# A change to a kernel

A Trainium2 kernel in raw Bass. Each change is traced through the code before it is run; then its result is given, and at the end why.

## The inputs

From the reference program:

~~~python
D_MODEL = 1024
BATCH = 1
SEQ = 1024
DEPTH = 1
N_Q_HEADS = 8
N_KV_HEADS = 2
HEAD_DIM = 64
GQA_GROUP = N_Q_HEADS // N_KV_HEADS
ATTN_WIDTH = N_Q_HEADS * HEAD_DIM
KV_WIDTH = N_KV_HEADS * HEAD_DIM
WINDOW = 128
BLOCK = 128
N_BUCKETS = 32
MAX_DISTANCE = 128
POOL_WINDOWS = (2, 4, 8, 16)
N_POOL_GROUPS = len(POOL_WINDOWS)
POOL_WIDTH = D_MODEL // 2
POOL_GROUP_DIM = POOL_WIDTH // N_POOL_GROUPS
MIX_WIDTH = ATTN_WIDTH + POOL_WIDTH
IN_WIDTH = ATTN_WIDTH + 2 * KV_WIDTH + POOL_WIDTH
D_FF = 2816
MACARON_WEIGHT = 0.5
PLE_DIM = 256
EPS = 1e-6
NEG_INF = -1e30
kernel_name = "hybrid_swa_sink_pool_macaron_ple"
_drawn_inputs = setup_inputs
def setup_inputs(seed: int = 0) -> dict:
    key = jax.random.key(seed)
    ks = jax.random.split(key, 24)
    f32 = jnp.float32
    def nrm(k, shape, scale):
        return jax.random.normal(k, shape, f32) * scale
    def gain(k, shape):
        return 1.0 + 0.05 * jax.random.normal(k, shape, f32)
    L = DEPTH
    return {
        "x": nrm(ks[0], (BATCH, SEQ, D_MODEL), 1.0),
        "p": nrm(ks[1], (DEPTH, BATCH, SEQ, PLE_DIM), 1.0),
        "ffn1_norm": gain(ks[2], (L, D_MODEL)),
        "ffn1_w_gu": nrm(ks[3], (L, D_MODEL, 2 * D_FF), D_MODEL ** -0.5),
        "ffn1_w_down": nrm(ks[4], (L, D_FF, D_MODEL), D_FF ** -0.5),
        "mix_norm": gain(ks[5], (L, D_MODEL)),
        "w_in": nrm(ks[6], (L, D_MODEL, IN_WIDTH), D_MODEL ** -0.5),
        "q_norm": gain(ks[7], (L, HEAD_DIM)),
        "k_norm": gain(ks[8], (L, HEAD_DIM)),
        "rel_bias": nrm(ks[9], (N_BUCKETS, N_Q_HEADS), 0.5),
        "sinks": nrm(ks[10], (L, N_Q_HEADS), 1.0),
        "pool_w": nrm(ks[11], (L, N_POOL_GROUPS, POOL_GROUP_DIM, POOL_GROUP_DIM), POOL_GROUP_DIM ** -0.5),
        "pool_scale": gain(ks[12], (L, POOL_WIDTH)),
        "w_out": nrm(ks[13], (L, MIX_WIDTH, D_MODEL), MIX_WIDTH ** -0.5),
        "ffn2_norm": gain(ks[14], (L, D_MODEL)),
        "ffn2_w_gu": nrm(ks[15], (L, D_MODEL, 2 * D_FF), D_MODEL ** -0.5),
        "ffn2_w_down": nrm(ks[16], (L, D_FF, D_MODEL), D_FF ** -0.5),
        "ple_norm": gain(ks[17], (L, D_MODEL)),
        "ple_w_gate": nrm(ks[18], (L, D_MODEL, D_MODEL), D_MODEL ** -0.5),
        "ple_b_gate": nrm(ks[19], (L, D_MODEL), 0.02),
        "ple_w_proj": nrm(ks[20], (L, PLE_DIM, D_MODEL), PLE_DIM ** -0.5),
        "ple_post_norm": gain(ks[21], (L, D_MODEL)),
    }
def setup_inputs(seed=0):
    import zlib
    import numpy as np
    out = dict(_drawn_inputs(seed))
    spreads = {}
    factors = {'ffn1_norm': 2.8,
     'q_norm': 8.0,
     'k_norm': 8.0,
     'sinks': 178.351,
     'ffn2_norm': 3.611,
     'ple_norm': 25.298,
     'ple_b_gate': 62.304,
     'ple_post_norm': 9.432,
     'rel_bias': 3.211,
     'pool_scale': 4.248}
    for name, (base, spread) in spreads.items():
        noise = np.random.default_rng([zlib.crc32(name.encode()), seed]).standard_normal(out[name].shape)
        drawn = base * np.exp(spread * noise) if base else spread * noise
        out[name] = __import__('jax').numpy.asarray(drawn.astype(out[name].dtype))
    for name, factor in factors.items():
        out[name] = (out[name] * factor).astype(out[name].dtype)
    return out
~~~

## The kernel

This version passes the check below. Parts that the changes do not touch are left out, as marked.

~~~python
import math
from contextlib import ExitStack
import numpy as np
import concourse.bass as bass
from concourse import mybir
F32 = mybir.dt.float32
F32R = mybir.dt.float32r
ACT = mybir.ActivationFunctionType
ALU = mybir.AluOpType
P = 128
D_MODEL = 1024
SEQ = 1024
# ... lines 13 to 25 left out
KT = D_MODEL // P
KH = KT // 2
PT_TILES = PLE_DIM // P
HALF = SEQ // 2
NB = SEQ // P
HB = NB // 2
HPK = N_Q_HEADS // N_KV_HEADS
NG = len(POOL_WINDOWS)
HALO = max(POOL_WINDOWS)
FT = D_FF // P
FH = FT // 2
UNIT = KT * P
SKEW = 3 * P
C_G = {"ffn1": 0, "mix": 8, "ffn2": 16, "ple": 24, "post": 32}
C_BGATE, C_PSCALE, C_QN, C_KN, C_SINK, C_EPS, C_EPSQ = 40, 48, 52, 53, 54, 62, 63
N_SMALL = 64
C_GAIN = [C_G["ffn1"], C_G["mix"], C_G["ffn2"], C_G["ple"]]
K_ID, K_ONES, K_BLK, K_RC = 0, P, 2 * P, 3 * P
N_CONST = K_RC + NG * HALO
W_PROJ, W_IN, N_IN = 0, 2, 10
W_OUT = W_IN + N_IN
W_GATE = W_OUT + KT
# ... lines 48 to 50 left out
SLOTS = 4
LAG = 5
P1, P2, Q6, Q7, Q5, Q4, Q3 = range(7)
# ... lines 54 to 56 left out
QUADS = FT
# ... lines 58 to 67 left out
TR = 10
# ... lines 69 to 91 left out
TOK1_ORDER = [4, 5, 6, 7, 0, 1, 2, 3]
# ... lines 93 to 95 left out
NET = 8
# ... lines 97 to 162 left out
U_QUAD = (3, 4)
GQ = KT // 2
# ... lines 165 to 168 left out
GATE_UNITS = [("p", j) for j in range(GQ)] + [("a", j) for j in range(GQ)] + [("b", j) for j in range(GQ)]
GATE_UNITS += [("c", 0), ("c", 1)]
UNIT_PART = {P1: ("p", 0), P2: ("p", 1), Q6: ("a", 0), Q4: ("a", 1), Q7: ("b", 0), Q5: ("b", 1)}
def gate_part(s, j):
    if s == Q3:
        return GATE_UNITS.index(("c", j // 2)), j % 2
    kind, half = UNIT_PART[s]
    return GATE_UNITS.index((kind, j)), half
# ... lines 177 to 185 stand in the diff
GATE_S_AT = {x: i for i, x in enumerate(GATE_S)}
TOK1_POS = {k: i for i, k in enumerate(TOK1_ORDER)}
U_GATE0 = N_IN + KT
N_SPLIT = U_GATE0 + len(GATE_UNITS)
SPLITS = [list(range(U_GATE0)), list(range(U_GATE0, N_SPLIT))]
UNIT_LOADS = [1 if u < U_GATE0 else {"p": 1, "a": 2, "b": 3, "c": 2}[GATE_UNITS[u - U_GATE0][0]] for u in range(N_SPLIT)]
UNIT_SUMS = [0 if u < U_GATE0 else {"p": 0, "a": 3, "b": 2, "c": 0}[GATE_UNITS[u - U_GATE0][0]] for u in range(N_SPLIT)]
def unit_of(step):
    return dram_unit(step[2], step[3]) if step[0] == "win" else W_OUT + step[2]
def freed_table():
    kinds = {"e": 0, "act": 0, "lo": 0, "res": RES_FFN}
# ... lines 197 to 217 left out
def program(nc, xT, pT, units, gu, wd, poolw, small, const, onehot, rel, band_row, band, hl, e_dram, actc, wdc, x1, out):
    with ExitStack() as ctx:
# ... lines 220 to 223 left out
        def place(name, shape, at, dt=F32):
            assert base <= at and at + size_of(shape) <= limit, (name, at, limit)
            return nc.alloc_sbuf_tensor_at(name, list(shape), dt, offset=at)
        KB = 1024
        r0 = base
        s_at = r0 + 32 * KB
        r2 = s_at + 112 * KB
        extra_at = r2 + 64 * KB
# ... lines 232 to 241 left out
        x_sb = place("x_sb", (P, KT, SEQ), r0)
# ... lines 243 to 249 left out
        ab, bb, cb = s_at, s_at + 32 * KB, s_at + 64 * KB
        h_hi = [place(f"h_hi{a}", (P, KT, HALF), (ab, bb)[a], F32R) for a in (0, 1)]
        h_lo = [place(f"h_lo{a}", (P, KT, HALF), (ab, bb)[a] + 16 * KB, F32R) for a in (0, 1)]
# ... lines 253 to 276 left out
        hn_at = [cb + 44 * KB + 2 * KB * i for i in (0, 1)]
        hn = [place(f"hn{i}", (P, HALF), hn_at[i]) for i in (0, 1)]
        raw = [place(f"raw{i}", (P, 2 * UNIT), r2 + 8 * KB * i) for i in (0, 1)]
        def t_at(i):
            return r2 + 16 * KB + 4 * KB * i
        def t_slot(n):
            return (n + 2) % TR
        t_f = [place(f"t_f{i}", (P, 4 * P), t_at(i)) for i in range(TR)]
        t_lo = [place(f"t_lo{i}", (P, 4 * P), t_at(i), F32R) for i in range(TR)]
# ... lines 286 to 292 stand in the diff
        dn_lo = [place(f"dn_lo{i}", (P, 2 * HALF), ring_at[i], F32R) for i in range(RING)]
        dn_hi = [place(f"dn_hi{i}", (P, 2 * HALF), ring_at[i] + 4 * KB, F32R) for i in range(RING)]
        dp = [place(f"dp{d}", (P, HALF), t_at(8) + 2 * KB * d) for d in range(KH)]
        acc_at, rstd_at, g0_at = (r3, r3 + 4 * KB), (r3 + 2 * KB, r3 + 6 * KB), (r3 + 8 * KB, extra_at)
# ... lines 297 to 302 stand in the diff
        ub_at = r2 + 16 * KB
        ub = place("ub", (P, NG, UB), ub_at)
# ... lines 305 to 336 left out
        e_root = [place(f"e_root{a}", (P, HALF), bb + 2 * KB * a) for a in (0, 1)]
        hf = [place("h0_f", (P, KT, HALF), r2 + 40 * KB), place("h1_f", (P, KT, HALF), r2)]
        gs_hi = {Q7: place("gq7_hi", (P, KH, HALF), r2 + 16 * KB, F32R), Q6: place("gq6_hi", (P, KH, HALF), r2 + 32 * KB, F32R),
                 Q5: place("gq5_hi", (P, KH, HALF), ab, F32R), Q3: place("gq3_hi", (P, KH, HALF), ab + 8 * KB, F32R)}
        gs_lo = {Q7: place("gq7_lo", (P, KH, HALF), r2 + 24 * KB, F32R), Q6: place("gq6_lo", (P, KH, HALF), r2 + 56 * KB, F32R),
                 Q5: place("gq5_lo", (P, KH, HALF), ab + 16 * KB, F32R), Q3: place("gq3_lo", (P, KH, HALF), ab + 24 * KB, F32R)}
        def gs_source(s, kk):
# ... lines 344 to 357 stand in the diff
        ones = const_sb[:, K_ONES:K_ONES + P]
        blockones = const_sb[:, K_BLK:K_BLK + P]
        NEGM, SM, ES, DEN, RCP, MX = range(6)
        def col(c):
            return small_sb[:, c:c + 1]
        def tok(a):
            return slice(a * HALF, (a + 1) * HALF)
        def plain(ap):
            return ap.bitcast(F32)
# ... lines 367 to 392 left out
        def sem(name):
            return ctx.enter_context(nc.semaphore(name))
# ... lines 395 to 399 left out
        unit_in, unit_hi, unit_lo, unit_out = sem("unit_in"), sem("unit_hi"), sem("unit_lo"), sem("unit_out")
        w_in = [sem(f"w_in{i}") for i in range(SLOTS)]
# ... lines 402 to 406 left out
        rel_one, band_made, band_copied = sem("rel_one"), sem("band_made"), sem("band_copied")
        band_row_out, band_out = sem("band_row_out"), sem("band_out")
# ... lines 409 to 418 stand in the diff
        std_made, rstd_made = sem("std_made"), sem("rstd_made")
        h_normed, h_rounded, h_split = sem("h_normed"), sem("h_rounded"), sem("h_split")
# ... lines 421 to 425 left out
        act_made, act_mixed, act_out = sem("act_made"), sem("act_mixed"), sem("act_out")
# ... lines 427 to 440 left out
        y_made, y_out = sem("y_made"), sem("y_out")
        freed_sem = {"e": e_copied, "act": main_copied, "lo": pool_split, "res": res_added}
        def copied(step):
            kind, value = FREED[MAIN_AT[step]]
            assert kind == "act"
            return value
        def h_count(nrm, k):
            return KT * H_AT[nrm] + (TOK1_POS[k] if nrm == 7 else k) + 1
        def gate_count(s, j):
# ... lines 450 to 466 stand in the diff
            return (KT - 1) * nrm + i
        def gu_count(ph, q, s):
# ... lines 469 to 495 left out
        def dn_count(ph, j, k, d=KH - 1):
# ... lines 497 to 517 left out
        def _(sp):
            def unit_load(n):
# ... lines 520 to 529 left out
                sp.dma_start(plain(w_lo[s][:, :]), hl[mix_unit(n) - W_IN][:, UNIT:2 * UNIT]).then_inc(w_in[s], 16)
            def split_load(u):
                if u:
                    sp.wait_ge(unit_out, 32 * u)
                if u < U_GATE0:
                    sp.dma_start(unit_f[:, :], units[W_IN + u]).then_inc(unit_in, 16)
                    return
                kind, j = GATE_UNITS[u - U_GATE0]
                one, two = slice(0, UNIT // 2), slice(UNIT // 2, UNIT)
                first, second = units[W_GATE + 2 * j], units[W_GATE + 2 * j + 1]
                if kind == "p":
# ... lines 541 to 554 stand in the diff
                sp.dma_start(hl[u][:, UNIT:2 * UNIT], plain(unit_low[:, :])).then_inc(unit_out, 16)
            def mix_unit(n):
                return unit_of(MIXU[n - U_MIX]) if n < U_GATE else W_GATE + n - U_GATE
# ... lines 558 to 591 left out
            def e_piece(n):
# ... lines 593 to 603 left out
                sp.dma_start(e_part[d > 0][:, :], e_dram[a, :, d, :]).then_inc(e_back, 16)
            def e_parts(a):
                sp.wait_ge(e_added, (a + 1) * (KT - 1))
                sp.dma_start(e_dram[a, :, KT, :], e_part[0][:, :]).then_inc(e_parted, 16)
            def ffn(ph, first_units):
                for q in (0, 1):
                    sp.wait_ge(t_split, t_count(ph, 4 * q + 3))
# ... lines 611 to 618 stand in the diff
                    if q % 2 == 0:
                        act_store(ph, q // 2 - 1)
                    n = q - E_QUAD
                    if ph == 0 and n in (KT, 2 * KT):
# ... lines 623 to 629 stand in the diff
                        sp.dma_start(band, band_row.unsqueeze(1).to_broadcast([N_Q_HEADS, P, SKEW])).then_inc(band_out, 16)
                    if q == QUADS - 1:
                        ring_load(ph, 4)
                    if q + 3 < QUADS:
                        sp.wait_ge(t_split, t_count(ph, GU_AT[(q + 1, Q3)]))
                        quad_load(ph, q + 3)
                ring_load(ph, 5)
                for i in range(RING, STEPS):
                    if RING + 1 <= i <= RING + len(LAST):
                        last_store(ph, i - RING - 1)
                    if i == FH + 1:
# ... lines 641 to 643 left out
                        sp.wait_ge(act_made, (ph + 1) * 2 * QUADS)
# ... lines 645 to 647 left out
                    if ph == 0 and E_LOAD <= i < E_LOAD + 2:
# ... lines 649 to 651 left out
                        sp.dma_start(e_root[i - E_LOAD][:, :], e_dram[i - E_LOAD, :, KT, :]).then_inc(e_root_in, 16)
# ... lines 653 to 659 stand in the diff
                        if ph == 0:
                            sp.wait_ge(x_step, ph * XS + 3 * KH)
                            skewed = bass.AP(tensor=band.tensor, offset=P - 1,
# ... lines 663 to 682 stand in the diff
            def pj_load(i):
                s, c = pj_part(i)
                sp.dma_start(pj_raw[s][:, c], units[W_PROJ + s][:, c]).then_inc(pj_in[i], 16)
            for k in range(PT_TILES):
                sp.dma_start(p_raw[:, k, tok(0)], pT[k * P:(k + 1) * P, tok(0)]).then_inc(p_in[k], 16)
# ... lines 688 to 692 left out
            sp.dma_start(p_raw[:, :, tok(1)], pT[:, tok(1)].rearrange("(k p) t -> p k t", p=P)).then_inc(p_in[2], 16)
# ... lines 694 to 710 left out
            ffn(1, list(range(U_GATE, U_GATE + SLOTS)))
            def gate_load(m):
                sp.wait_ge(main_made, len(MAIN) + UNIT_READ[m - SLOTS])
                sp.dma_start(plain(w_hi[m % SLOTS][:, :]), hl[U_GATE0 + m][:, 0:UNIT]).then_inc(w_in[m % SLOTS], 16)
# ... lines 715 to 747 stand in the diff
            steps = [0]
# ... lines 749 to 752 left out
            def pool_input(a, g):
# ... lines 754 to 763 left out
                if a == 0:
                    first, c = slice(HALO, 2 * HALO), K_RC + g * HALO
# ... lines 766 to 795 left out
            for step in PLAN:
                if step[0] == "prep":
                    pool_input(*step[1:])
                elif step[0] == "win" and step[2] in ("k", "q") and QKS_AT[step[1:]] < N_PARTS:
# ... lines 800 to 802 left out
                    pool.tensor_tensor(qs_lo[j % 2][:, :], qb[j % 2][:, :], plain(qs_hi[j % 2][:, :]),
# ... lines 804 to 833 stand in the diff
                pe.matmul(ps, whi, vhi, start=first, stop=False, skip_group_check=onto)
# ... lines 835 to 851 left out
            def norm_sum(nrm):
                pe.wait_ge(squares_added, acc_count(nrm, KT - 1))
                if nrm in (3, 7):
                    pe.wait_ge(res_added, res_base(nrm // 4) + RES_FFN)
                if nrm not in (2, 6, 7):
                    wait_sum_bank(("norm", nrm))
                pe.matmul(norm_bank(nrm)[:, :], ones, acc[nrm % 2][:, :], start=True, stop=True).then_inc(sum_made, 1)
# ... lines 859 to 873 left out
            def wait_first_bank(ph, q, u, a):
# ... lines 875 to 888 left out
                if b == 7:
                    pe.wait_ge(std_made, 4 * ph + 2)
            def first_product(ph, n):
# ... lines 892 to 894 left out
                for k in range(KT):
# ... lines 896 to 898 left out
                    pe.wait_ge(s_split, s_count(ph, "h", a, k))
# ... lines 900 to 905 stand in the diff
                    pe.wait_ge(g0_made, conv_gate_count(ph, 0, q - 2) if q < 4 else g0_count(ph, q - 2))
                elif s == P2:
                    pe.wait_ge(p1_copied, q_count(ph, q))
                elif s == Q6:
                    if q < 4:
                        pe.wait_ge(act_made, conv_act_count(ph, 0, q - 2))
# ... lines 912 to 943 left out
            def down(ph):
                for i in range(STEPS):
# ... lines 946 to 976 left out
                    if i == J[Q7] * FH + 3:
                        norm_sum(4 * ph + 2)
                    if ph == 0 and i == E_SUM:
                        e_sums(0)
                        e_sums(1)
# ... lines 982 to 989 stand in the diff
            pe.wait_ge(warm_set, 1)
# ... lines 991 to 1027 left out
            for step in PLAN:
# ... lines 1029 to 1105 left out
                elif kind == "wout":
                    n, m, a = MAIN_AT[step], MIXU_AT[step], step[1]
                    pe.wait_ge(attn_split, NB * (a + 1))
                    if a and step[2] < 2:
                        terms(main_bank[n % 2], m % SLOTS, a, range(HPK), start=False).then_inc(main_made, 1)
# ... lines 1111 to 1114 left out
                    eight(main_bank[n % 2], m % SLOTS, a).then_inc(main_made, 1)
            ffn(1)
            def gate_operand(s, kk):
                if s in (P1, P2):
# ... lines 1119 to 1125 stand in the diff
                    pe.wait_ge(x_step, xs_q7(1, j))
                elif s == P2:
                    pe.wait_ge(main_copied, gate_copied(j))
                elif s == Q4:
                    pe.wait_ge(std_made, 8)
                elif s == Q6:
# ... lines 1132 to 1158 left out
        def _(act):
            def square(nrm, i, src):
# ... lines 1161 to 1167 left out
                else:
                    act.wait_ge(squares_added, acc_count(nrm, i - 2))
                act.activation(dst[:, :], src, ACT.Square).then_inc(square_made, 1)
            def std(nrm):
                act.wait_ge(sum_made, nrm + 1)
                if nrm in (4, 5):
                    act.wait_ge(h_normed, h_count(nrm - 2, KT - 1))
                elif nrm >= 2:
                    act.wait_ge(s_made, (nrm // 4 + 1) * N_MADE)
                act.activation(rstd[nrm % 2][:, :], norm_bank(nrm)[:, :], ACT.Sqrt, bias=col(C_EPS),
# ... lines 1178 to 1184 stand in the diff
                    act.wait_ge(gu_made, ph * NGU + FIRST)
                elif what == ("h", 1, 0) and ph == 0:
                    for i in range(NET):
                        act.wait_ge(e_moved[i], 16 * (2 * KT // NET))
                act.activation(operand("hi", what), source(what), ACT.Copy).then_inc(s_rounded, 1)
            def round_first(ph, n):
                q, b = n // 4, n % 4
                act.wait_ge(gu_in[q % 2], 16 * (ph * QUADS // 2 + q // 2 + 1))
                act.activation(t_hi[t_slot(n)][:, :], weight_block(q, b), ACT.Copy).then_inc(t_rounded, 1)
# ... lines 1194 to 1364 left out
            for step in PLAN:
# ... lines 1366 to 1408 left out
                elif kind == "scores":
                    u = step[1]
                    off = P if u < 2 else 0
                    for pair in (0, 1):
                        two = slice(2 * pair, 2 * pair + 2)
# ... lines 1414 to 1437 left out
                elif kind == "wout":
# ... lines 1439 to 1441 left out
                    act.dma_start(x1[d * P:(d + 1) * P, tok(a)], x_sb[:, d, tok(a)]).then_inc(x1_out[a], 16)
# ... lines 1443 to 1445 left out
            def gate_copy(j):
                act.wait_ge(main_made, gate_count(P1, j))
                act.activation(gp[j][:, :], gate_bank(P1, j)[:, :], ACT.Copy).then_inc(main_copied, 1)
            def gate_sigmoid(n):
# ... lines 1450 to 1457 stand in the diff
                act.activation(gate_sig(n)[:, :], src, ACT.Sigmoid,
# ... lines 1459 to 1487 stand in the diff
        @block.vector
        def _(dve):
# ... lines 1490 to 1500 left out
            def reciprocal(nrm):
                r = rstd[nrm % 2][:, :]
                dve.wait_ge(std_made, nrm + 1)
                dve.reciprocal(r, r).then_inc(rstd_made, 1)
                dve.wait_ge(rstd_made, nrm + 1)
            def norm_tile(nrm, k):
                if nrm < 6 and h_count(nrm, k) > 2:
                    dve.wait_ge(h_split, h_count(nrm, k) - 2)
                g = C_GAIN[nrm // 2] + k
                dve.scalar_tensor_tensor(hn_of(nrm, k), x_sb[:, k, tok(nrm % 2)], col(g), rstd[nrm % 2][:, :],
# ... lines 1511 to 1518 stand in the diff
                if k:
                    split_tile(nrm, k - 1)
            def make_h(ph, a, k):
                x = x_sb[:, k, tok(a)]
                if ph and k == 0:
                    dve.wait_ge(x1_out[a], 16 * KT)
                dve.scalar_tensor_tensor(x, x, col(C_GAIN[2 * ph] + k), rstd[a][:, :], ALU.mult, ALU.mult).then_inc(s_made, 1)
            def split_s(ph, *what):
                dve.wait_ge(s_rounded, s_count(ph, *what))
                dve.tensor_tensor(operand("lo", what), source(what), plain(operand("hi", what)), ALU.subtract).then_inc(s_split, 1)
# ... lines 1529 to 1533 left out
            def add_t(ph, q, i):
# ... lines 1535 to 1541 left out
                one, two = [(weight_block(q, B11), weight_block(q, B12)), (tile[Q5], weight_block(q, B22)),
# ... lines 1543 to 1654 left out
            def quad(ph, q):
# ... lines 1656 to 1669 left out
                if q > 2:
# ... lines 1671 to 1678 stand in the diff
                    make_c22(ph, q)
# ... lines 1680 to 1684 left out
                    split_t(ph, *x)
# ... lines 1686 to 1691 stand in the diff
                if 0 <= q - U_QUAD[ph] < len(SPLITS[ph]):
                    split_unit(SPLITS[ph][q - U_QUAD[ph]])
# ... lines 1694 to 1698 left out
            def ring_split(ph, i):
                slot = i % RING
                dve.wait_ge(dn_rounded, ph * STEPS + i + 1)
                dve.tensor_tensor(dn_lo[slot][:, :], d_f[slot][:, :], plain(dn_hi[slot][:, :]), ALU.subtract).then_inc(dn_split, 1)
            def half_add(x, term, sign=1.0):
                return dve.scalar_tensor_tensor(x, term, sign * MACARON_WEIGHT, x, ALU.mult, ALU.add)
            def sum_unit(u):
                if not UNIT_SUMS[u]:
                    return
                dve.wait_ge(unit_in, unit_loaded(u))
                one, two = slice(0, UNIT // 2), slice(UNIT // 2, UNIT)
                f0, f1, g0_, g1_ = unit_f[:, one], unit_f[:, two], unit_g[:, one], unit_g[:, two]
                steps_of = {"a": [(f0, g0_), (f0, g1_), (f1, f0)], "b": [(f1, f0), (f0, g0_)]}
                for i, (to, term) in enumerate(steps_of[GATE_UNITS[u - U_GATE0][0]]):
                    if i:
                        dve.wait_ge(unit_summed, sum(UNIT_SUMS[:u]) + i)
                    dve.tensor_tensor(to, to, term, ALU.add).then_inc(unit_summed, 1)
# ... lines 1716 to 1721 stand in the diff
            def down(ph):
                na, nb, r = 4 * ph + 2, 4 * ph + 3, res_base(ph)
                def out_tile(a, h, d):
                    return x_sb[:, h * KH + d, tok(a)]
                def post_p2(d):
                    dve.wait_ge(dn_made, dn_count(ph, J[P2], FH - 1, d))
                    dve.wait_ge(x_back[0], 16 * KH * (ph + 1))
                    half_add(out_tile(0, 0, d), bank2_of(P2, d)[:, :]).then_inc(res_added, 1)
# ... lines 1730 to 1757 left out
                def post_q4(d):
                    dve.wait_ge(dn_made, dn_count(ph, J[Q4], FH - 1, d))
                    dve.wait_ge(x_step, xs_q7(ph, d))
                    half_add(out_tile(1, 0, d), bank2_of(Q4, d)[:, :]).then_inc(res_added, 1)
# ... lines 1762 to 1767 stand in the diff
                                post_p2(d)
                        elif 5 <= e < 5 + KH - 1:
                            accumulate(na, e - 4)
                    elif j == J[Q5]:
# ... lines 1772 to 1842 left out
                    split_first(0, k + 3)
# ... lines 1844 to 1850 stand in the diff
                    nrm = step[1]
# ... lines 1852 to 1868 left out
                elif kind == "scores":
# ... lines 1870 to 1872 left out
                    for pair in (0, 1):
# ... lines 1874 to 1878 left out
                        two, c = slice(2 * pair, 2 * pair + 2), C_SINK + u % 2 * HPK + 2 * pair
# ... lines 1880 to 1882 left out
                    for pair in (0, 1):
                        two = slice(2 * pair, 2 * pair + 2)
# ... lines 1885 to 1901 left out
                elif kind == "wout":
# ... lines 1903 to 1905 left out
                    dve.wait_ge(main_made, n + 1)
                    x = x_sb[:, d, tok(a)]
                    dve.tensor_tensor(x, x, main_bank[n % 2][:, :], ALU.add).then_inc(res_added, 1)
# ... lines 1909 to 1911 left out
            for i in range(sum(T_EARLY), sum(T_EARLY) + T_GAP):
                split_first(1, T_ITEMS[i])
# ... lines 1914 to 1927 stand in the diff
                    dve.tensor_tensor(gs_lo[s][:, kk, :], gs_source(s, kk), plain(gs_hi[s][:, kk, :]),
                                      ALU.subtract).then_inc(h_split, 1)
            def gate_w2(j):
                dve.wait_ge(main_made, gate_count(Q6, j))
                dve.tensor_tensor(gp[j][:, :], gate_bank(Q6, j)[:, :], gp[j][:, :], ALU.subtract).then_inc(gate_mixed, 1)
            def gate_w3(j):
                dve.wait_ge(main_made, gate_count(Q7, j))
                dve.wait_ge(gate_mixed, mixed_count("w2", j))
                dve.tensor_tensor(gw[j][:, :], gate_bank(Q7, j)[:, :], gp[j][:, :], ALU.add).then_inc(gate_mixed, 1)
# ... lines 1937 to 1944 stand in the diff
                dve.tensor_tensor(gw[j][:, :], gate_bank(Q5, j)[:, :], gw[j][:, :], ALU.add).then_inc(gate_mixed, 1)
            def gate_c12(j):
                dve.wait_ge(main_made, gate_count(Q3, j))
                dve.tensor_tensor(gp[j][:, :], gate_bank(Q3, j)[:, :], gp[j][:, :], ALU.add).then_inc(gate_mixed, 1)
            reciprocal(7)
            for i, k in enumerate(TOK1_ORDER):
# ... lines 1951 to 1981 stand in the diff
                    gated_out(GQ + j - 1)
                gate_c21(j)
            for j in range(GQ):
                gate_c22(j)
                gated_out(2 * GQ + j - 1)
            for j in range(GQ):
# ... lines 1988 to 1990 left out
def build(nc, xT, pT, units, gu, wd, poolw, small, const, onehot, rel, out):
# ... lines 1992 to 1994 left out
    e_dram = nc.dram_tensor("e_dram", (2, P, KT + 1, HALF), F32, kind="Internal").ap()
# ... lines 1996 to 2027 left out
def kernel(x, p, ffn1_norm, ffn1_w_gu, ffn1_w_down, mix_norm, w_in, q_norm, k_norm,
# ... lines 2029 to 2040 left out
    units = np.concatenate([proj, pack_square(w_in), pack_square(w_out), pack_square(np.asarray(ple_w_gate)[0])])
# ... lines 2042 to 2065 left out
~~~

## The check

Each version is built for the chip and then run in the instruction-level simulator with its race detector on. The run must end, and the outputs must be finite and agree with the reference within bounds. A version can fail by a data race, a semaphore race, a deadlock, NaN or inf, wrong values, a read of memory that it has not written, or a refusal by the build. The simulator fills memory that was never written with NaN and refuses most reads of bytes that still belong to an earlier tile.

## Change 1, to the kernel above

~~~diff
--- before.py
+++ after.py
@@ -177,9 +177,10 @@
 UNIT_READ = [max(n for n, x in enumerate(GATE_SEQ) if gate_part(*x)[0] == m) + 1 for m in range(len(GATE_UNITS))]
 GATE_OUT = [(0, 2 * j) for j in range(GQ)] + [(1, 2 * j) for j in range(GQ)]
 GATE_OUT += [(1, 2 * j + 1) for j in range(GQ)] + [(0, 2 * j + 1) for j in range(GQ)]
-E_RING = 6
-POOL_OUTS = 3 * GQ
-GATE_S = [(s, kk) for s in (Q6, Q7, Q5, Q3) for kk in range(KH)]
+E_FIRST = 28
+E_SCALE = [30, 31, 32] + list(range(46, 55)) + list(range(59, 63))
+assert len(E_SCALE) == 2 * KT
+GATE_S = [(s, kk) for s in (Q6, Q5, Q7, Q3) for kk in range(KH)]
 MIX_SEQ = [("w2", j) for j in range(GQ)] + [(x, j) for j in range(GQ) for x in ("w3", "c21")]
 MIX_SEQ += [(x, j) for x in ("c22", "c12") for j in range(GQ)]
 MIX_AT = {x: i for i, x in enumerate(MIX_SEQ)}
@@ -286,7 +287,6 @@
         t_hi = [place(f"t_hi{i}", (P, 4 * P), t_at(i) + 2 * KB, F32R) for i in range(TR)]
         unit_f = place("unit_f", (P, UNIT), t_at(TR + 1))
         unit_rounded = place("unit_rounded", (P, UNIT), t_at(TR), F32R)
-        unit_g = place("unit_g", (P, UNIT), t_at(TR))
         unit_low = place("unit_low", (P, UNIT), t_at(TR + 1), F32R)
         ring_at = [r2, r2 + 8 * KB, t_at(10), t_at(0), t_at(2), t_at(4)]
         d_f = [place(f"d_f{i}", (P, 2 * HALF), ring_at[i]) for i in range(RING)]
@@ -297,6 +297,7 @@
         acc = [place(f"acc{a}", (P, HALF), acc_at[a]) for a in (0, 1)]
         rstd = [place(f"rstd{a}", (P, HALF), rstd_at[a]) for a in (0, 1)]
         p1 = [place("p1_0", (P, HALF), acc_at[0]), place("p1_1", (P, HALF), rstd_at[0])]
+        unit_g = place("unit_g", (P, UNIT), acc_at[1])
         g0 = [place(f"g0_{i}", (P, HALF), g0_at[i]) for i in (0, 1)]
         UB = HALO + HALF
         q_sb = place("q_sb", (P, HPK, SEQ), r2)
@@ -344,14 +345,20 @@
             return {Q7: hf[0][:, kk, :], Q6: hf[1][:, KH + kk, :], Q5: hf[1][:, kk, :], Q3: hf[0][:, KH + kk, :]}[s]
         gp = [place(f"gp{j}", (P, HALF), cb + 32 * KB + 2 * KB * j) for j in range(GQ)]
         gw = [place(f"gw{j}", (P, HALF), r2 + 40 * KB + 2 * KB * j) for j in range(GQ)]
-        e_at = [hn_at[0], hn_at[1], rstd_at[0], cb + 40 * KB, acc_at[1], rstd_at[1]]
-        eg = [place(f"eg{i}", (P, HALF), e_at[i]) for i in range(E_RING)]
-        re_sb = [place("re0", (P, HALF), extra_at), place("re1", (P, HALF), cb + 42 * KB)]
-        sig = [place("sig0", (P, HALF), g0_at[0]), place("sig1", (P, HALF), acc_at[0])]
+        h1g_hi = place("h1g_hi", (P, KH, HALF), r2 + 16 * KB, F32R)
+        h1g_lo = place("h1g_lo", (P, KH, HALF), r2 + 24 * KB, F32R)
+        eg = place("eg", (P, 2 * KT, HALF), bb)
+        re_sb = [place(f"re{a}", (P, HALF), hn_at[a]) for a in (0, 1)]
+        sig_at = [g0_at[0], acc_at[0], hn_at[0], hn_at[1]]
+        sig = [place(f"sig{i}", (P, HALF), sig_at[i]) for i in range(GQ)]
         def gate_bank(s, j):
             return bank[j if s == Q4 else KH + j]
         def gate_sig(n):
-            return sig[n % 2] if n < 2 * GQ else (gw if n < 3 * GQ else gp)[n % GQ]
+            return sig[n % GQ] if n < 2 * GQ else (gw if n < 3 * GQ else gp)[n % GQ]
+        def rounded_of(nrm, k):
+            return h1g_hi[:, k - KH, :] if nrm == 7 else h_hi[nrm % 2][:, k, :]
+        def low_of(nrm, k):
+            return h1g_lo[:, k - KH, :] if nrm == 7 else h_lo[nrm % 2][:, k, :]
         def hn_of(nrm, k):
             return hf[nrm - 6][:, k, :] if nrm >= 6 else hn[k % 2][:, :]
         ident = const_sb[:, K_ID:K_ID + P]
@@ -409,10 +416,9 @@
         bias_in = sem("bias_in")
         e_copied = sem("e_copied")
         e_moved = [sem(f"e_moved{i}") for i in range(NET)]
-        re_moved = [sem(f"re_moved{a}") for a in (0, 1)]
+        re_out = [sem(f"re_out{a}") for a in (0, 1)]
         gate_gated, gate_mixed, e_scaled = sem("gate_gated"), sem("gate_mixed"), sem("e_scaled")
-        gq76_made, gq53_made = sem("gq76_made"), sem("gq53_made")
-        y_pool, unit_summed = sem("y_pool"), sem("unit_summed")
+        gs_made, unit_summed = sem("gs_made"), sem("unit_summed")
         re_in = [sem(f"re_in{a}") for a in (0, 1)]
         main_made, main_copied, sig_made = sem("main_made"), sem("main_copied"), sem("sig_made")
         square_made, squares_added, sum_made = sem("square_made"), sem("squares_added"), sem("sum_made")
@@ -450,17 +456,14 @@
             return len(MAIN) + GATE_AT[(s, j)] + 1
         def gate_copied(j):
             return sum(kind == "act" for kind, _ in FREED) + j + 1
+        def gs_made_count(s, kk):
+            return KH * (Q7, Q5, Q6, Q3).index(s) + kk + 1
         def gs_count(s, kk):
             return h_count(7, TOK1_ORDER[KH - 1]) + GATE_S_AT[(s, kk)] + 1
         def mixed_count(what, j):
             return MIX_AT[(what, j)] + 1
         def unit_loaded(u):
             return 16 * sum(UNIT_LOADS[:u + 1])
-        def wait_out(engine, n):
-            if n < POOL_OUTS:
-                engine.wait_ge(y_pool, n + 1)
-            else:
-                engine.wait_ge(y_made, n - POOL_OUTS + 1)
         def sq_count(nrm, i):
             return KT * nrm + i + 1
         def acc_count(nrm, i):
@@ -541,14 +544,23 @@
                     sp.dma_start(unit_f[:, :], first).then_inc(unit_in, 16)
                 elif kind == "a":
                     sp.dma_start(unit_f[:, :], first).then_inc(unit_in, 16)
-                    sp.dma_start(unit_g[:, :], second).then_inc(unit_in, 16)
                 elif kind == "b":
                     sp.dma_start(unit_f[:, one], second[:, one]).then_inc(unit_in, 16)
                     sp.dma_start(unit_f[:, two], first[:, one]).then_inc(unit_in, 16)
-                    sp.dma_start(unit_g[:, one], second[:, two]).then_inc(unit_in, 16)
                 else:
                     for i, part in enumerate((one, two)):
                         sp.dma_start(unit_f[:, part], units[W_GATE + 4 * j + 2 * i + 1][:, two]).then_inc(unit_in, 16)
+            def split_extra(u):
+                if not UNIT_SUMS[u]:
+                    return
+                kind, j = GATE_UNITS[u - U_GATE0]
+                second = units[W_GATE + 2 * j + 1]
+                if sum(UNIT_SUMS[:u]):
+                    sp.wait_ge(unit_summed, sum(UNIT_SUMS[:u]))
+                if kind == "a":
+                    sp.dma_start(unit_g[:, :], second).then_inc(unit_in, 16)
+                else:
+                    sp.dma_start(unit_g[:, 0:UNIT // 2], second[:, UNIT // 2:UNIT]).then_inc(unit_in, 16)
             def split_store(u):
                 sp.wait_ge(unit_lo, u + 1)
                 sp.dma_start(hl[u][:, 0:UNIT], plain(unit_rounded[:, :])).then_inc(unit_out, 16)
@@ -611,8 +623,12 @@
                     quad_load(ph, q + 2)
                 for q in range(1, QUADS):
                     u = q - U_QUAD[ph]
+                    if 0 <= u < len(SPLITS[ph]):
+                        split_extra(SPLITS[ph][u])
                     if 0 < u <= len(SPLITS[ph]):
                         split_store(SPLITS[ph][u - 1])
+                    if ph and 0 <= u < len(SPLITS[ph]):
+                        split_load(SPLITS[ph][u])
                     if q == QUADS - 1:
                         for i in range(4):
                             ring_load(ph, i)
@@ -623,7 +639,7 @@
                         e_parts(n // KT - 1)
                     if ph == 0 and 0 <= n < 2 * KT:
                         e_piece(n)
-                    if 0 <= u < len(SPLITS[ph]):
+                    if ph == 0 and 0 <= u < len(SPLITS[ph]):
                         split_load(SPLITS[ph][u])
                     if ph == 0 and q == BAND_QUAD:
                         sp.wait_ge(band_row_out, 16)
@@ -653,7 +669,7 @@
                     if ph == 0 and i == E_STORE:
                         sp.wait_ge(e_rstd, 2)
                         for a in (0, 1):
-                            sp.dma_start(e_dram[a, :, KT, :], e_root[a][:, :]).then_inc(re_moved[a], 16)
+                            sp.dma_start(e_dram[a, :, KT, :], e_root[a][:, :]).then_inc(re_out[a], 16)
                     if i >= FH + 4 and (i - FH - 4) % 4 == 0 and first_units:
                         unit_load(first_units.pop(0))
                     if i == 4 * FH:
@@ -663,20 +679,16 @@
                                              ap=[[SKEW - 1, P], [P * SKEW, N_Q_HEADS], [1, 2 * P]])
                             sp.wait_ge(band_out, 16)
                             sp.dma_start(bias[:, :, :], skewed).then_inc(bias_in, 16)
-                        else:
-                            for j in range(NET):
-                                sp.wait_ge(e_moved[j], 16 * (2 * KT // NET))
-                            for a in (0, 1):
-                                sp.wait_ge(re_moved[a], 16)
-                            sp.wait_ge(act_made, 4 * QUADS)
-                            sp.dma_start(re_sb[0][:, :], e_dram[0, :, KT, :]).then_inc(re_in[0], 16)
-                    if ph == 1 and 4 * FH < i <= 4 * FH + 2:
-                        e_load(i - 4 * FH - 1)
-            def e_load(n):
-                a, d = GATE_OUT[n]
-                if n >= E_RING:
-                    wait_out(sp, n - E_RING)
-                sp.dma_start(eg[n % E_RING][:, :], e_dram[a, :, d, :]).then_inc(e_moved[n % E_RING], 16)
+                    if ph == 1 and i == E_FIRST - 1:
+                        for j in range(NET):
+                            sp.wait_ge(e_moved[j], 16 * (2 * KT // NET))
+                        for a in (0, 1):
+                            sp.wait_ge(re_out[a], 16)
+                            sp.dma_start(re_sb[a][:, :], e_dram[a, :, KT, :]).then_inc(re_in[a], 16)
+                    if ph == 1 and E_FIRST <= i < E_FIRST + 2 * KT:
+                        n = i - E_FIRST
+                        a, d = GATE_OUT[n]
+                        sp.dma_start(eg[:, n, :], e_dram[a, :, d, :]).then_inc(e_moved[n % NET], 16)
             def x_load(k, rows, a, i):
                 sp.dma_start(x_sb[:, k:k + rows, tok(a)],
                              xT[k * P:(k + rows) * P, tok(a)].rearrange("(k p) t -> p k t", p=P)).then_inc(x_in[i], 16)
@@ -715,33 +727,20 @@
                 sp.dma_start(plain(w_lo[m % SLOTS][:, :]), hl[U_GATE0 + m][:, UNIT:2 * UNIT]).then_inc(w_in[m % SLOTS], 16)
             def store(n):
                 a, d = GATE_OUT[n]
-                wait_out(sp, n)
+                sp.wait_ge(y_made, n + 1)
                 sp.dma_start(out[d * P:(d + 1) * P, tok(a)], x_sb[:, d, tok(a)]).then_inc(y_out, 16)
-            sp.wait_ge(h_normed, h_count(6, KT - 1))
-            e_load(2)
-            sp.wait_ge(squares_added, acc_count(7, KT - 1))
-            e_load(3)
-            sp.dma_start(re_sb[1][:, :], e_dram[1, :, KT, :]).then_inc(re_in[1], 16)
-            sp.wait_ge(std_made, 8)
-            e_load(4)
-            for m in range(SLOTS, 2 * SLOTS - 1):
+            for m in range(SLOTS, 2 * SLOTS):
                 gate_load(m)
-            sp.wait_ge(h_normed, h_count(7, TOK1_ORDER[-1]))
-            e_load(5)
-            gate_load(2 * SLOTS - 1)
+            for n in (0, 1):
+                store(n)
             for n in range(SLOTS):
+                gate_load(2 * SLOTS + n)
+                if n >= 2:
+                    store(n)
+            for n in range(SLOTS, 4 * GQ):
+                if 2 * GQ <= n < 2 * GQ + 2:
+                    gate_load(3 * SLOTS + n - 2 * GQ)
                 store(n)
-                e_load(n + E_RING)
-                gate_load(2 * SLOTS + n)
-            for n in range(SLOTS, 2 * GQ):
-                store(n)
-                e_load(n + E_RING)
-                if n % 2:
-                    gate_load(3 * SLOTS + (n - SLOTS) // 2)
-            for n in range(2 * GQ, 4 * GQ):
-                store(n)
-                if n + E_RING < 4 * GQ:
-                    e_load(n + E_RING)
             sp.wait_ge(y_out, 16 * 4 * GQ)
         @block.gpsimd
         def _(pool):
@@ -804,30 +803,6 @@
                                        ALU.subtract).then_inc(qk_split, 1)
             pool.wait_ge(pool_in, 2 * NG)
             down_weights(1)
-            def scale_e(n):
-                a = GATE_OUT[n][0]
-                pool.wait_ge(re_in[a], 16)
-                pool.wait_ge(e_moved[n % E_RING], 16 * (2 * KT // NET + n // E_RING + 1))
-                e = eg[n % E_RING][:, :]
-                pool.tensor_tensor(e, e, re_sb[a][:, :], ALU.mult).then_inc(e_scaled, 1)
-            for n in range(GQ):
-                scale_e(n)
-            for kk in range(KH):
-                pool.wait_ge(gq76_made, kk + 1)
-                pool.wait_ge(h_split, h_count(7, KH + kk))
-                q = hf[1][:, kk, :]
-                pool.tensor_tensor(q, q, hf[1][:, KH + kk, :], ALU.subtract).then_inc(gq53_made, 1)
-            for kk in range(KH):
-                pool.wait_ge(gq76_made, KH + kk + 1)
-                q = hf[0][:, KH + kk, :]
-                pool.tensor_tensor(q, q, hf[1][:, KH + kk, :], ALU.subtract).then_inc(gq53_made, 1)
-            for n in range(POOL_OUTS):
-                a, d = GATE_OUT[n]
-                x = x_sb[:, d, tok(a)]
-                pool.wait_ge(gate_gated, n + 1)
-                pool.tensor_tensor(x, x, eg[n % E_RING][:, :], ALU.add).then_inc(y_pool, 1)
-                if n + GQ < 4 * GQ:
-                    scale_e(n + GQ)
         @block.tensor
         def _(pe):
             def three(ps, whi, wlo, vhi, vlo, first, last, onto=False):
@@ -900,6 +875,8 @@
                     c, i = slice(k % KH * P, (k % KH + 1) * P), t_slot(at)
                     last = three(ps[:, :], t_hi[i][:, c], t_lo[i][:, c], operand("hi", ("h", a, k)),
                                  operand("lo", ("h", a, k)), k == 0, k == KT - 1)
+                    if (ph, n, k) == (0, 2, 1):
+                        norm_sum(1)
                 last.then_inc(gu_made, 1)
             def wait_bank(ph, q, s):
                 if s == P1:
@@ -982,8 +959,8 @@
             def ffn(ph):
                 for n in range(FIRST):
                     first_product(ph, n)
-                    if n == 1 - ph:
-                        norm_sum(4 * ph + 1)
+                    if ph and n == 0:
+                        norm_sum(5)
                 for q, s in GU_SEQ:
                     product(ph, q, s)
                 down(ph)
@@ -1119,7 +1096,7 @@
                     k = kk + KH * (s == P2)
                     return h_hi[0][:, k, :], h_lo[0][:, k, :]
                 if s == Q4:
-                    return h_hi[1][:, KH + kk, :], h_lo[1][:, KH + kk, :]
+                    return h1g_hi[:, kk, :], h1g_lo[:, kk, :]
                 return gs_hi[s][:, kk, :], gs_lo[s][:, kk, :]
             def wait_gate_bank(s, j):
                 if s == P1:
@@ -1178,7 +1155,7 @@
                                scale=1.0 / D_MODEL).then_inc(std_made, 1)
             def round_h(nrm, k):
                 act.wait_ge(h_normed, h_count(nrm, k))
-                act.activation(h_hi[nrm % 2][:, k, :], hn_of(nrm, k), ACT.Copy).then_inc(h_rounded, 1)
+                act.activation(rounded_of(nrm, k), hn_of(nrm, k), ACT.Copy).then_inc(h_rounded, 1)
             def round_s(ph, *what):
                 act.wait_ge(s_made, made(ph, *what))
                 if what[:2] == ("s", Q3):
@@ -1450,8 +1427,6 @@
                 if n < GQ:
                     act.wait_ge(main_made, gate_count(P2, n))
                     src = gate_bank(P2, n)[:, :]
-                    if n >= 2:
-                        act.wait_ge(gate_gated, n - 1)
                 else:
                     act.wait_ge(gate_mixed, mixed_count(("c21", "c22", "c12")[n // GQ - 1], n % GQ))
                     src = gate_sig(n)[:, :]
@@ -1459,29 +1434,26 @@
                                bias=col(C_BGATE + GATE_OUT[n][1])).then_inc(sig_made, 1)
             def gate_round(s):
                 for kk in range(KH):
-                    if s == Q6:
-                        act.wait_ge(gq76_made, KH + kk + 1)
+                    act.wait_ge(gs_made, gs_made_count(s, kk))
+                    if s == Q5:
+                        act.wait_ge(main_made, gate_count(P2, GQ - 1))
                     elif s == Q7:
-                        act.wait_ge(gq76_made, kk + 1)
-                    elif s == Q5:
-                        act.wait_ge(gq53_made, kk + 1)
-                        act.wait_ge(main_made, gate_count(P2, GQ - 1))
-                    else:
-                        act.wait_ge(gq53_made, KH + kk + 1)
+                        act.wait_ge(main_made, gate_count(Q4, GQ - 1))
                     act.activation(gs_hi[s][:, kk, :], gs_source(s, kk), ACT.Copy).then_inc(h_rounded, 1)
             for j in range(GQ - 1):
                 gate_copy(j)
             std(7)
+            for i, k in enumerate(TOK1_ORDER[:KH]):
+                round_h(7, k)
+                if i == 1:
+                    gate_copy(GQ - 1)
             gate_sigmoid(0)
-            gate_copy(GQ - 1)
-            for k in TOK1_ORDER[:KH]:
-                round_h(7, k)
             gate_sigmoid(1)
             gate_round(Q6)
+            gate_round(Q5)
             gate_sigmoid(2)
+            gate_sigmoid(3)
             gate_round(Q7)
-            gate_sigmoid(3)
-            gate_round(Q5)
             gate_round(Q3)
             for n in range(GQ, 4 * GQ):
                 gate_sigmoid(n)
@@ -1511,8 +1483,7 @@
                                          ALU.mult, ALU.mult).then_inc(h_normed, 1)
             def split_tile(nrm, k):
                 dve.wait_ge(h_rounded, h_count(nrm, k))
-                a = nrm % 2
-                dve.tensor_tensor(h_lo[a][:, k, :], hn_of(nrm, k), plain(h_hi[a][:, k, :]), ALU.subtract).then_inc(h_split, 1)
+                dve.tensor_tensor(low_of(nrm, k), hn_of(nrm, k), plain(rounded_of(nrm, k)), ALU.subtract).then_inc(h_split, 1)
             def tile(nrm, k):
                 if k < KT:
                     norm_tile(nrm, k)
@@ -1671,8 +1642,6 @@
                     if more:
                         split_t(ph, *todo[0])
                     make_w3(ph, q)
-                if 0 <= q - U_QUAD[ph] < len(SPLITS[ph]):
-                    sum_unit(SPLITS[ph][q - U_QUAD[ph]])
                 for x in todo[1:3]:
                     split_t(ph, *x)
                 if q > 2:
@@ -1686,6 +1655,8 @@
                 if not more:
                     for i in range(EARLY):
                         ring_split(ph, i)
+                if 0 <= q - U_QUAD[ph] < len(SPLITS[ph]):
+                    sum_unit(SPLITS[ph][q - U_QUAD[ph]])
                 make_c21(ph, q)
                 if ph == 0 and 0 <= q - E_QUAD < 2 * KT:
                     e_accumulate(q - E_QUAD)
@@ -1716,6 +1687,12 @@
             def split_unit(u):
                 dve.wait_ge(unit_hi, u + 1)
                 dve.tensor_tensor(unit_low[:, :], unit_f[:, :], plain(unit_rounded[:, :]), ALU.subtract).then_inc(unit_lo, 1)
+            def scale_e(n):
+                a, d = GATE_OUT[n]
+                dve.wait_ge(re_in[a], 16)
+                dve.wait_ge(e_moved[n % NET], 16 * (2 * KT // NET + n // NET + 1))
+                e = eg[:, n, :]
+                dve.scalar_tensor_tensor(e, e, col(C_G["post"] + d), re_sb[a][:, :], ALU.mult, ALU.mult).then_inc(e_scaled, 1)
             def split_poolw():
                 dve.wait_ge(poolw_hi, 1)
                 dve.tensor_tensor(pw_lo[:, :], raw_m[:, :], plain(pw_hi[:, :]), ALU.subtract).then_inc(poolw_split, 1)
@@ -1762,6 +1739,8 @@
                 for i in range(EARLY, STEPS):
                     ring_split(ph, i)
                     j, e = i // FH, i % FH
+                    if ph and i in E_SCALE:
+                        scale_e(E_SCALE.index(i))
                     if j == J[Q6]:
                         if e == 2:
                             for d in range(KH):
@@ -1844,7 +1823,7 @@
             ffn(0)
             dve.wait_ge(bias_in, 16)
             for a in (0, 1):
-                dve.wait_ge(re_moved[a], 16)
+                dve.wait_ge(re_out[a], 16)
             for step in PLAN:
                 kind = step[0]
                 if kind == "norm":
@@ -1914,14 +1893,12 @@
             ffn(1)
             def gated_out(n):
                 a, d = GATE_OUT[n]
-                e, x = eg[n % E_RING][:, :], x_sb[:, d, tok(a)]
+                e, x = eg[:, n, :], x_sb[:, d, tok(a)]
                 dve.wait_ge(sig_made, n + 1)
                 dve.wait_ge(e_scaled, n + 1)
-                dve.scalar_tensor_tensor(e, gate_sig(n)[:, :], col(C_G["post"] + d), e, ALU.mult,
-                                         ALU.mult).then_inc(gate_gated, 1)
-                if n >= POOL_OUTS:
-                    dve.wait_ge(gate_gated, n + 1)
-                    dve.tensor_tensor(x, x, e, ALU.add).then_inc(y_made, 1)
+                dve.tensor_tensor(e, e, gate_sig(n)[:, :], ALU.mult).then_inc(gate_gated, 1)
+                dve.wait_ge(gate_gated, n + 1)
+                dve.tensor_tensor(x, x, e, ALU.add).then_inc(y_made, 1)
             def gate_split(s, kks):
                 for kk in kks:
                     dve.wait_ge(h_rounded, gs_count(s, kk))
@@ -1937,8 +1914,7 @@
             def gate_c21(j):
                 n = GQ + j
                 dve.wait_ge(gate_mixed, mixed_count("w3", j))
-                if n >= 2:
-                    dve.wait_ge(gate_gated, n - 1)
+                dve.wait_ge(gate_gated, n - GQ + 1)
                 dve.tensor_tensor(gate_sig(n)[:, :], gate_bank(Q4, j)[:, :], gw[j][:, :], ALU.subtract).then_inc(gate_mixed, 1)
             def gate_c22(j):
                 dve.wait_ge(main_made, gate_count(Q5, j))
@@ -1951,31 +1927,37 @@
                 norm_tile(7, k)
                 if 1 <= i <= KH:
                     split_tile(7, TOK1_ORDER[i - 1])
+            def gate_sum(s, kk):
+                to, one, two, first = {Q7: (hf[0][:, kk, :], hf[1][:, kk, :], hf[0][:, kk, :], None),
+                                       Q5: (hf[1][:, kk, :], hf[1][:, kk, :], hf[1][:, KH + kk, :], None),
+                                       Q6: (hf[1][:, KH + kk, :], hf[1][:, KH + kk, :], hf[0][:, kk, :], Q7),
+                                       Q3: (hf[0][:, KH + kk, :], hf[0][:, KH + kk, :], hf[1][:, KH + kk, :], Q6)}[s]
+                if first is None:
+                    dve.wait_ge(h_normed, h_count(7, kk))
+                else:
+                    dve.wait_ge(gs_made, gs_made_count(first, kk))
+                dve.tensor_tensor(to, one, two, ALU.subtract).then_inc(gs_made, 1)
+            for s in (Q7, Q5):
+                for kk in range(KH):
+                    gate_sum(s, kk)
             for kk in range(KH):
-                q = hf[0][:, kk, :]
-                dve.wait_ge(h_normed, h_count(7, kk))
-                dve.tensor_tensor(q, hf[1][:, kk, :], q, ALU.subtract).then_inc(gq76_made, 1)
-            gated_out(0)
-            for kk in range(KH):
-                q = hf[1][:, KH + kk, :]
-                dve.wait_ge(gq53_made, kk + 1)
-                dve.wait_ge(gq76_made, kk + 1)
-                dve.tensor_tensor(q, q, hf[0][:, kk, :], ALU.subtract).then_inc(gq76_made, 1)
+                gate_sum(Q6, kk)
                 if kk:
                     gate_split(Q6, [kk - 1])
             gate_split(Q6, [KH - 1])
+            gated_out(0)
+            gate_split(Q5, range(KH))
             gated_out(1)
+            for kk in range(KH):
+                gate_sum(Q3, kk)
+            gate_w2(0)
             gate_split(Q7, range(KH))
+            gate_w2(1)
             gated_out(2)
-            gate_w2(0)
-            gate_split(Q5, (0, 1))
+            gate_w2(2)
             gated_out(3)
-            gate_w2(1)
-            gate_split(Q5, (2, 3))
-            gate_w2(2)
-            gate_split(Q3, (0, 1))
             gate_w2(3)
-            gate_split(Q3, (2, 3))
+            gate_split(Q3, range(KH))
             for j in range(GQ):
                 gate_w3(j)
                 if j:
~~~

### Trace

1. Hunks in order.
 - Constants: E_RING and POOL_OUTS go; E_FIRST=28 and E_SCALE come; GATE_S becomes Q6, Q5, Q7, Q3.
 - `unit_g` moves from t_at(TR) to acc_at[1].
 - `h1g_hi`/`h1g_lo` lie at r2+16K and r2+24K; `eg` is 16 tiles at bb; `re_sb` is at hn_at; `sig` has four slots.
 - Semaphores: re_moved is renamed re_out; gq76_made and gq53_made become gs_made; y_pool goes.
 - SP: `split_extra` is new, `split_load` moves in ph 1, and all E loads run at i=28..43.
 - The gpsimd tail is removed. PE moves norm_sum(1) and gives Q4 the h1g operands.
 - ACT reorders rounds and sigmoids. DVE takes over scale_e, the sums and all output adds, and moves sum_unit.

2. List lengths. E_SCALE has 3 + 9 + 4 = 16 entries, equal to 2*KT, so the assert holds. STEPS covers seven groups of FH=11, so 62 lies inside the loop. This closes.

3. gs_made numbering. The count uses `(Q7, Q5, Q6, Q3).index(s)`. DVE issues Q7 (1..4), Q5 (5..8), Q6 (9..12), Q3 (13..16), so they match. Does Q6 read the new hf[0][kk]? It waits for gs_made >= kk+1, which is Q7's increment. Q3 for kk waits for 9+kk, Q6's increment. Q5 reads hf[1][KH+kk] before Q6 overwrites it, in DVE order. The values equal the removed pool arithmetic.

4. Rounding of tiles 4..7. Q6 overwrites hf[1][4..7]. The loop has already run split_tile for TOK1_ORDER[0..3] = 4..7, and each waits for h_rounded, so ACT's reads are finished. Closed by `dve.wait_ge(h_rounded, h_count(nrm, k))`.

5. h1g against gq7. h1g_hi shares r2+16K..24K with gq7_hi, and the lo parts share 24K..32K. Could Q7's round destroy Q4's operand? ACT has `act.wait_ge(main_made, gate_count(Q4, GQ - 1))`, and DVE writes gq7_lo only after that round. The earlier owners are down ring slots 3 and 4. round_h(7,·) comes after sum_made 8, whose matmul waits for the residual adds, which follow the down products. The Trainium skill's TensorE page states that matmuls start and complete in program order. This closes.

6. sig slots. sig[2] and sig[3] share hn_at with re_sb. The last re_sb read is scale_e(15) at i=62 on DVE, before the final res_added; ACT writes sig[2] after std(7), which descends from it. For c21, n=4..7 reuses sig[j], and the wait is gate_gated >= j+1. gated_out(0) to gated_out(3) precede the loop. Each gated_out now multiplies, waits for gate_gated n+1, then adds. The post gain was moved into scale_e, so the product is unchanged.

7. eg covers bb..bb+32K, which also holds h_hi[1] and h_lo[1]. Loads start at i=28. The ring has six slots and 28-6=22=2*FH, so a ring wait would place this behind two product groups. Whether the down operands still use bb is in left-out lines. No finding rests on it.

8. E load semaphores. SP issues `eg[:, n, :]` with `.then_inc(e_moved[n % NET], 16)`, NET=8, one load per i. n=0 is issued at i=28, n=3 at 31, n=7 at 35, n=8 at 36, n=11 at 39, n=15 at 43. Phase 0 leaves each e_moved at 32. DVE waits for 16*(2 + n//8 + 1): 48 for n=3 and 64 for n=11.

9. Can another increment meet the wait for 48? scale_e(3) sits at E_SCALE[3]=46. Load 11 uses the same e_moved[3] and is issued at SP's i=39. The printed E-load branch between them waits on nothing. DVE's step 46 follows ring_split(46), whose data SP loads after passing earlier ring turns, so nothing holds load 11 behind scale_e(3). Unless the ring waits, which are left out, order the two loads, both DMAs can be in flight, each adding sixteen separate increments to a value of 32. A value of 48 could then be, for example, ten from load 3 and six from load 11.

10. Does queue order close it? Both come from SP. The Trainium skill's DMA page says completion is not FIFO per issuing engine, and warns that two DMAs in flight sharing one semaphore can satisfy the first wait early. The removed code held load n+6 behind wait_out for output n, so each semaphore had one load outstanding. The same exposure would exist for n=4..7 against n=12..15 (scaled at 47..50, loaded at 40..43). This is a suspicion followed to a failure.

11. Would the wait be harmless for n=0..2? They are scaled at 30..32 and loads 8..10 are issued at 36..38, close behind the ring turn. The exact ring wait is left out, so this stays undecided and is not needed.

12. split_extra and unit_in. In ph 1, U_QUAD is 4 and the first "a" unit is index 4, at q=8. `if sum(UNIT_SUMS[:u])` is 0 there, so unit_g is loaded with no wait. It increments unit_in before split_store of index 3 has waited for unit_lo. Unit 3's consumer waits for its own total on unit_in, and its load was issued at q=7. The t_split wait before q=8 concerns splits for the next quad, while split_unit(3) comes after them in DVE's quad 7. A second mixed-increment exposure is possible; ACT's unit lines are left out. For later "a" and "b" units the unit_summed wait closes it.

13. unit_g at acc_at[1] also covers rstd_at[1], 4 KiB in all. By q=8 the norm 5 scaling is done, and norm 7 writes acc[1] only in down, after the sums. Tile (a) loads 4 KiB and (b) 2 KiB, matching what sum_unit reads. This closes.

14. Deadlock check. scale_e(0) at DVE i=30 needs SP's i=28; (1) at 31 needs 29; (2) at 32 needs 30; (3) at 46 needs 31. SP runs ahead of the split by the ring depth, so these resolve. ACT's Q5 round waits for P2, and P2 waits for gate_copy(3), which is now after the second round_h; those rounds need only DVE's norm_tile. No cycle appears.

15. Weighing. The arithmetic, the renumbered counts and the reused buffers hold up. The strongest fault is e_moved[3..7] with two unordered loads in flight and an intermediate wait; it exists on every schedule because load n+8 is issued with no wait on load n. The unit_in overlap is the second, possible one. The forecast is a semaphore race. The remaining doubt is whether the detector treats one issuing queue as ordered.

Verdict before the run: it fails with a semaphore race (chance of passing: 36 in 100).

### Result

The version failed with a semaphore race.

~~~text
SemaphoreRace: SP (I-954) increments semaphore 119:unit_in from 352 to 368 and is not ordered after Activation (I-12758)'s wait for it >= 352, which can be met by SP (I-951) (incremented it to 352) and also by this update: on hardware the wait may pass after either.
~~~

## Trying a fix

Step 12 found it: SP I-951 brings `unit_in` to 352 for unit 21; I-954 is unit 22's unguarded `unit_g` load. Its first use must wait for unit 21's `unit_lo`, which `split_store` awaits next anyway. Step 9's `e_moved` slip needs the earlier load's landing.

~~~diff
--- before.py
+++ after.py
@@ -558,4 +558,6 @@
                 if sum(UNIT_SUMS[:u]):
                     sp.wait_ge(unit_summed, sum(UNIT_SUMS[:u]))
+                else:
+                    sp.wait_ge(unit_lo, u)
                 if kind == "a":
                     sp.dma_start(unit_g[:, :], second).then_inc(unit_in, 16)
@@ -689,4 +691,6 @@
                         n = i - E_FIRST
                         a, d = GATE_OUT[n]
+                        if n >= NET:
+                            sp.wait_ge(e_moved[n % NET], 16 * (2 * KT // NET + n // NET))
                         sp.dma_start(eg[:, n, :], e_dram[a, :, d, :]).then_inc(e_moved[n % NET], 16)
             def x_load(k, rows, a, i):
~~~

`unit_lo` >= 22 follows the split of unit 21, hence the increments counted to 352. For loads 8 to 15, SP waits for 48 on the same `e_moved`, which only load n - 8 can supply; that load was issued eight turns earlier, so no cycle arises. Buffer counts and addresses stay as they were. The remaining risk is an overlap of `eg` or `re_sb` with operands whose uses are in left-out lines. Chance of passing: 66 in 100.

The patched version passed the check.

The run confirms that the patched version passes; it was not run on a chip. Waiting for `unit_lo` cures the `unit_in` fault and gives up that first extra load's overlap with the previous unit's split. The word "must" in the try was too strict: by the rule below, a wait by SP for `unit_in` >= 352 would also order the load (not run). Calling the `e_moved` fault a "slip" guesses at left-out ring waits, so that hunk may be more order than needed.

## Why change 1 failed

An increment that a wait did not count, but that could meet it in place of one it counted, is safe only when it is ordered after that wait, or after the increments that the wait counted. Before the change, `sp.wait_ge(unit_out, 32 * u)` stood ahead of both loads in `split_load`.

A chip would be exposed too (not run): the Trainium skill's DMA page says two DMAs in flight on one semaphore can satisfy a wait early, so stale `unit_f` could be rounded.

The trace in hindsight. The forecast of a semaphore race was right, but step 15 ranked another place first: it called the `unit_in` overlap of step 12 "the second, possible one". The message settles step 12's doubt about Activation's left-out lines.

Step 12's closure for later units holds on printed lines. `sum_unit` waits for its unit's full `unit_in` total before `unit_summed` rises, so the next extra load is ordered after the increments that any wait up to that total counted.

Step 10's "suspicion followed to a failure" and step 15's "strongest fault" are both `e_moved`. No run reported it. The printed lines show no wait between the two loads, but the ring waits are left out, so step 9's "nothing holds load 11 behind scale_e(3)" and step 15's "it exists on every schedule" are not settled. The patched version orders those loads and so does not decide it either.

To carry over. When a DMA load is moved ahead of the store wait that used to guard it, check every trip, and the first in particular, where a wait guarded by a running sum may be skipped. See whether the load shares a semaphore with an earlier load and is ordered neither after the wait for that earlier load nor after the increments that this wait counted.
